# A change to a kernel

A Trainium2 kernel in raw Bass. Each change is traced through the code before it is run; then its result is given, and at the end why.

## The inputs

From the reference program:

~~~python
D_MODEL = 1024
BATCH = 1
SEQ = 256
DEPTH = 2
N_A = DEPTH // 2
N_B = DEPTH - N_A
H_A = 16
NOPE_A = 64
ROPE_A = 32
V_A = 64
Q_LORA = 768
KV_LORA = 256
WIDTH_A = H_A * V_A
QBLOCK = 128
H_B = 16
HD_B = 64
WIDTH_B = H_B * HD_B
MOBA_BLOCK = 256
MOBA_TOPK = 3
QCHUNK = 8
THETA = 10000.0
LN_EPS = 1e-5
RMS_EPS = 1e-6
ALPHA = (2 * DEPTH) ** 0.25
BETA = (8 * DEPTH) ** (-0.25)
DEPTH_2 = 1
EPS = 1e-6
GRID_W = 64
D_MIX = D_MODEL
GLA_HEADS = 4
GLA_DK = 64
GLA_DV = 128
GLA_KEY_WIDTH = GLA_HEADS * GLA_DK
GLA_WIDTH = GLA_HEADS * GLA_DV
GLA_GATE_RANK = 16
GLA_GATE_NORM = 16.0
GLA_CHUNK = 64
ATT_HEADS = 8
ATT_KV_HEADS = 2
ATT_HEAD_DIM = 64
ATT_WIDTH = ATT_HEADS * ATT_HEAD_DIM
ATT_KV_WIDTH = ATT_KV_HEADS * ATT_HEAD_DIM
Q_BLOCK = 128
ROPE_THETA = 10000.0
N_GROUPS = 8
EXPERTS_PER_GROUP = 8
N_EXPERTS = N_GROUPS * EXPERTS_PER_GROUP
TOP_K = 2
D_EXPERT = 512
MOE_BLOCK = 128
D_IN = 2336
_drawn_inputs = setup_inputs
def setup_inputs(seed=0):
    out = dict(first_inputs(seed))
    for name, value in second_inputs(seed + 1).items():
        if name != "x":
            out[name + "_2"] = value
    return out
def setup_inputs(seed=0):
    import zlib
    import numpy as np
    out = dict(_drawn_inputs(seed))
    spreads = {}
    factors = {'mla_q_norm': 8.0,
     'mla_kv_norm': 8.0,
     'gla_up_fwd_bias_2': 3.324,
     'gla_up_bwd_bias_2': 2.951,
     'gla_out_gain_2': 6.815,
     'q_norm_gain_2': 3.028,
     'k_norm_gain_2': 4.171,
     'att_out_gain_2': 3.177,
     'norm2_gain_2': 2.891,
     'b_group_2': 6.954,
     'b_expert_2': 8.0,
     'final_gain_2': 2.834}
    for name, (base, spread) in spreads.items():
        noise = np.random.default_rng([zlib.crc32(name.encode()), seed]).standard_normal(out[name].shape)
        drawn = base * np.exp(spread * noise) if base else spread * noise
        out[name] = __import__('jax').numpy.asarray(drawn.astype(out[name].dtype))
    for name, factor in factors.items():
        out[name] = (out[name] * factor).astype(out[name].dtype)
    return out
~~~

## The kernel

This version passes the check below. Parts that the changes do not touch are left out, as marked.

~~~python
from contextlib import ExitStack
import numpy as np
import concourse.bass as bass
from concourse import mybir
ALU = mybir.AluOpType
ACT = mybir.ActivationFunctionType
AX = mybir.AxisListType
F32 = mybir.dt.float32
F32R = mybir.dt.float32r
BF16 = mybir.dt.bfloat16
I32 = mybir.dt.int32
P = 128
D = 1024
SEQ = 256
TILES = SEQ // P
KD = D // P
# ... lines 17 to 20 left out
HD = 64
# ... lines 22 to 30 left out
QH, KVH = 8, 2
# ... lines 32 to 35 left out
GROUP = 4
# ... lines 37 to 39 left out
RING = 6
FRONT = 4
FRONT_SLOT = (4, 0, 2, 3)
SLOT = 4096
LAG = 2
BLOCKS = (
    [("mla_w_in", 8, a, n) for a, n in ((0, 512), (512, 512), (1024, 416), (1440, 320), (1760, 320))]
    + [("mla_w_uq", 6, 384 * b, 384) for b in range(4)]
    + [("mla_w_ukv", 2, 0, 2048)]
# ... lines 49 to 52 left out
    + [("w_in_2", 8, a, n) for a, n in ((1536, 416), (1952, 384), (0, 512), (512, 512), (1024, 512))]
    + [("w_out_2", 8, 512 * b, 512) for b in range(2)]
)
JOBS = []
for _name, _n, _tile_outer in (("mla_w_in", 5, 0), ("mla_w_uq", 4, 0), ("mla_w_ukv", 4, 0), ("mla_w_o", 2, 1),
                               ("moba_w_kv", 4, 0), ("moba_w_in", 4, 0), ("moba_w_o", 2, 1),
                               ("w_in_2", 5, 0), ("w_out_2", 2, 1)):
    if _name in ("moba_w_kv", "w_in_2"):
# ... lines 61 to 66 left out
JOB = {job: n for n, job in enumerate(JOBS)}
def block_of(job):
    name, b, _ = job
# ... lines 70 to 82 stand in the diff
_at = 0
for _n, (_name, _w) in enumerate((("mla", 4), ("ln0t0", 1), ("ln0t1", 1), ("ln1t0", 1), ("ln1t1", 1),
                                  ("norm1t0", 1), ("norm1t1", 1),
# ... lines 86 to 90 left out
GAIN_Q, GAIN_N1, GAIN_MIX, GAIN_N2, GAIN_ROWS = 0, 8, 16, 24, 32
# ... lines 92 to 129 left out
    at, out = 0, {}
# ... lines 131 to 134 left out
def build(nc, t):
    where, const_cols = const_layout()
    with ExitStack() as ctx:
        def sb(name, shape, dt=F32):
            return ctx.enter_context(nc.sbuf_tensor(name, shape, dt))
        def sem(name):
            return ctx.enter_context(nc.semaphore(name))
# ... lines 142 to 147 left out
        def shared(name, shape, at):
            return nc.alloc_sbuf_tensor_at(name, shape, F32R, offset=at)
# ... lines 150 to 152 left out
        ring = sb("ring", [P, RING, SLOT])
        ring_lo = shared("ring_lo", [P, RING, SLOT], ring_at)
# ... lines 155 to 157 left out
        xt = sb("xt", [P, KD, SEQ])
        xt_hi = shared("xt_hi", [P, KD, SEQ], xt_at)
        expert_area = nc.alloc_sbuf_tensor_at("expert_area", [P, KD * SEQ], F32, offset=xt_at)
        spare_at = aligned()
        spare = sb("spare", [P, 2, SLOT])
        def within_spare(name, shape, at, dt=F32):
# ... lines 164 to 168 left out
        xt_lo = within_spare("xt_lo", [P, KD, SEQ], SLOT, F32R)
        rope_g = within_spare("rope_g", [P, 4, 128], SLOT + 2048)
        z_in = within_spare("z_in", [P, TILES, 32], SLOT + 2560)
        ident_b = within_spare("ident_b", [P, P], SLOT + 2624, BF16)
        causal_b = within_spare("causal_b", [P, P], SLOT + 2688, BF16)
        wide = sb("wide", [P, TILES, D])
        val_at = aligned()
        val = sb("val", [P, TILES, D])
        stage_at = aligned()
        stage = sb("stage", [P, 4, 512])
        early_down = nc.alloc_sbuf_tensor_at("early_down", [P, SLOT], F32, offset=val_at)
        qk_at = aligned()
        qk = sb("qk", [P, 8192])
# ... lines 182 to 187 stand in the diff
        head_gain = tmp[:, 1, 0:2 * HD]
        gain_cols = sb("gain_cols", [P, GAIN_ROWS])
        var = sb("var", [P, RSQRT_COLS])
        rstd = sb("rstd", [P, RSQRT_COLS])
        power = sb("power", [P, 20])
        router_w = sb("router_w", [P, KD, NG + NE])
        router_b = sb("router_b", [P, NG + NE])
        pick_gain = sb("pick_gain", [P, KD])
# ... lines 196 to 217 left out
        gla_qk = stage[:, 0:2, :]
        decay = stage[:, 2:4, :]
        state = stage.rearrange("p n (a e) -> p n a e", a=2)
# ... lines 221 to 227 left out
        picked = expert_area[:, 0:1024].rearrange("p (c s) -> p c s", c=KD)
# ... lines 229 to 292 left out
        gqa_ready = sem("gqa_ready")
        decay_in_psum = sem("decay_in_psum")
# ... lines 295 to 306 left out
        gla_summed = sem("gla_summed")
# ... lines 308 to 316 left out
        first_gate_up_landed = [sem(f"first_gate_up_landed{i}") for i in range(GROUP)]
        first_down_landed = [sem(f"first_down_landed{i}") for i in range(GROUP)]
# ... lines 319 to 347 left out
        block = ctx.enter_context(nc.Block())
# ... lines 349 to 356 left out
        UNITS_G = QH * TILES
# ... lines 358 to 375 left out
        def slot_of(b):
            return FRONT_SLOT[b % FRONT]
        def hi_of(b, piece):
# ... lines 379 to 391 stand in the diff
        def quarter_signal(i):
            return quarter_landed[i] if i < 3 else block_landed[0]
        def split_ahead(b, n):
            return SPLIT[SPLIT.index(b) + n]
        def keys_of(kind, tile):
            return SEQ if kind == "g" else P * (tile + 1)
        @block.sync
        def _(sp):
            sp.dma_start(consts[:, 0:P], t["consts"][:, 0:P]).then_inc(ident_landed, 16)
            x_rows = t["x"].rearrange("b (t p) d -> p (b t) d", p=P)
            w_rows = t["mla_w_in"][0][:, 0:512].rearrange("(c p) n -> p c n", p=P)
            for i in range(4):
                if i < 2:
                    half = slice(512 * i, 512 * i + 512)
                    sp.dma_start(res[:, :, half], x_rows[:, :, half]).then_inc(x_landed[i], 16)
                sp.dma_start(quarter_of(i)[0].rearrange("p (c n) -> p c n", c=2),
                             w_rows[:, 2 * i:2 * i + 2, :]).then_inc(quarter_signal(i), 16)
            def load_small():
                rows = ((GAIN_Q, t["mla_q_norm"], 6), (6, t["mla_kv_norm"], 2), (GAIN_N1, t["norm1_gain_2"], 8),
                        (GAIN_MIX, t["gla_out_gain_2"], 1), (GAIN_MIX + 1, t["gla_out_gain_2"], 1),
                        (GAIN_MIX + 2, t["gla_out_gain_2"], 1), (GAIN_MIX + 3, t["gla_out_gain_2"], 1),
                        (GAIN_MIX + 4, t["att_out_gain_2"], 4),
                        (GAIN_N2, t["norm2_gain_2"], 8))
                for a, src, n in rows:
                    sp.dma_start(gain_rows[a:a + n, :], src[0].rearrange("(r p) -> r p", p=P)).then_inc(gains_landed, 16)
                for dst, src in ((router_b[:, 0:NG], t["b_group_2"]), (router_b[:, NG:], t["b_expert_2"]),
                                 (head_gain[:, 0:HD], t["q_norm_gain_2"]), (head_gain[:, HD:], t["k_norm_gain_2"])):
                    sp.dma_start(dst, src.to_broadcast([P, src.shape[1]])).then_inc(small_landed, 16)
                sp.dma_start(pick_gain[:], t["norm2_gain_2"][0].rearrange("(p c) -> p c", c=KD)).then_inc(
                    small_landed, 16)
            def load_router():
                for src, a, n in ((t["w_group_2"], 0, NG), (t["w_expert_2"], NG, NE)):
                    sp.dma_start(router_w[:, :, a:a + n], src[0].rearrange("(c p) n -> p c n", p=P)).then_inc(
                        router_landed, 16)
            for b, (name, kc, first, n) in enumerate(BLOCKS):
                if b == 0:
                    continue
                if b >= FRONT:
                    sp.wait_ge(proj_in_psum, LAST_JOB[b - FRONT] + 1)
                w = t[name]
                src = (w if name == "moba_w_kv" else w[0])[:, first:first + n].rearrange("(c p) n -> p c n", p=P)
                dst = ring[:, slot_of(b), 0:kc * n].rearrange("p (c n) -> p c n", c=kc)
                sp.dma_start(dst, src).then_inc(block_landed[b % FRONT], 16)
                if b == 13:
                    load_router()
                if b == 2:
                    load_small()
                    sp.dma_start(consts[:, P:], t["consts"][:, P:]).then_inc(consts_landed, 16)
            def gate_or_up(name, e, dst, signal):
                src = t[name][0, bass.ds(e, 1)].rearrange("e (p c) f -> p (e c f)", c=KD)
                sp.dma_start(dst, src).then_inc(signal, 16)
            def down(e, dst, signal):
                src = t["w_down_2"][0, bass.ds(e, 1)].rearrange("e (a p k) n -> p (e a) (k n)", a=2, k=2)
                sp.dma_start(dst.rearrange("p (a n) -> p a n", a=2), src).then_inc(signal, 16)
            def load_expert(e, parity, gate_up_free, down_free):
                gate_up_free()
                for k, name in enumerate(("w_gate_2", "w_up_2")):
                    gate_or_up(name, e, ring[:, 3 * parity + k, :], gate_up_landed[parity])
                down_free()
                down(e, ring[:, 5 - 3 * parity, :], down_landed[parity])
            def projected(name, b):
                sp.wait_ge(proj_in_psum, JOB[name, b, TILES - 1] + 1)
            def hidden_taken(count):
                return lambda: sp.wait_ge(hidden_in_psum, count)
            def down_taken(count):
                return lambda: sp.wait_ge(down_in_psum, count)
            def load_further_experts(first, rounds, before=0):
                with sp.Fori(0, rounds) as r:
                    for i in range(GROUP):
                        taken = before + first + GROUP * r + (GROUP - 1 + i)
                        load_expert(GROUP * r + (first + GROUP + i), i % 2, hidden_taken(taken), down_taken(taken))
            def load_last_expert():
                e = NE - 1
                gate_up = ring[:, 3:5, :].rearrange("p m (c f) -> p m c f", c=KD)
                hidden_taken(e - 1)()
                src = t["w_gate_2"][0, e].rearrange("(p c) f -> p c f", c=KD)
                sp.dma_start(gate_up[:, 0], src).then_inc(last_landed[0], 16)
                src = t["w_up_2"][0, e].rearrange("(p c) f -> p c f", c=KD)
                for half in range(2):
                    at = slice(4 * half, 4 * half + 4)
                    sp.dma_start(gate_up[:, 1, at], src[:, at]).then_inc(last_landed[half], 16)
                down_taken(e - 1)()
                src = t["w_down_2"][0, e].rearrange("(a p k) n -> a p (k n)", a=2, k=2)
                for half in range(2):
                    sp.dma_start(ring[:, 2, 2048 * half:2048 * half + 2048], src[half]).then_inc(
                        last_landed[2 + half], 16)
# ... lines 478 to 492 stand in the diff
                sp.wait_ge(gla_gated, 2)
# ... lines 494 to 502 stand in the diff
            gate_or_up("w_up_2", 4, ring[:, 1, :], gate_up_landed[0])
            down_taken(1)()
            down(3, ring[:, 2, :], first_down_landed[3])
            down_taken(2)()
            down(4, ring[:, 5, :], down_landed[0])
# ... lines 508 to 515 left out
            sp.wait_ge(routing_ready, 1)
            most = sp.value_load(largest[0:1, 0:1], min_val=0, max_val=SEQ)
            with sp.If(most > SLOTS):
                with sp.Fori(1, PASSES) as p:
# ... lines 520 to 522 left out
            for n in range(4):
                tile, half = n // 2, slice(512 * (n % 2), 512 * (n % 2) + 512)
                sp.wait_ge(out_ready, n + 1)
                sp.dma_start(t["out"][0, tile * P:(tile + 1) * P, half], wide[:, tile, half]).then_inc(out_stored, 16)
            sp.wait_ge(out_stored, 16 * 4)
        @block.gpsimd
# ... lines 529 to 563 left out
        @block.scalar
        def _(act):
            def split_first(i):
                w, _, hi = quarter_of(i)
                act.wait_ge(quarter_signal(i), 16)
                nc.scalar.copy(hi, w).then_inc(hi_ready, 1)
# ... lines 570 to 588 left out
            def squares(src, column, spare=tmp[:, 0, :]):
                return nc.scalar.activation(spare[:, 0:src.shape[-1]], src, ACT.Square,
# ... lines 591 to 596 left out
            def split_hi(b, piece, chunks=range(4)):
                k, w, _, hi = piece_of(b, piece)
                if piece == 0 and chunks[0] == 0:
                    act.wait_ge(block_landed[b % FRONT], 16 * (b // FRONT + 1))
# ... lines 601 to 613 stand in the diff
                for job in jobs:
                    if ahead is not None:
                        pieces = (job[2],) if ahead == 1 else range(2) if job[2] == 0 else ()
                        for piece in pieces:
                            split_hi(split_ahead(block_of(job), ahead), piece)
# ... lines 619 to 634 left out
            for n, job in enumerate([("mla_w_uq", b, tile) for b in range(4) for tile in range(TILES)]):
# ... lines 636 to 638 left out
                nc.scalar.mul(stage[:, n % 4, 0:384], src[:, 0:384], SCALE_A).then_inc(proj_in_sbuf, 1)
            for n, job in enumerate([("mla_w_ukv", b, tile) for b in range(4) for tile in range(TILES)]):
                if n == 0:
                    act.wait_ge(key_rope_placed, 1)
                if n in (2, 3, 5, 6):
                    split_hi(block_of(("mla_w_o", n // 4, 0)), (n - 2) % 3)
# ... lines 645 to 648 left out
                nc.scalar.copy(stage[:, n % 4, 0:4 * QKD].rearrange("p (h d) -> p h d", h=4)[:, :, 0:NOPE],
# ... lines 650 to 654 left out
            def head_squares(u):
                v = var[:, RSQRT["gla"][1]:RSQRT["gla"][1] + 4 * TILES]
                if u == 4:
                    act.wait_ge(gla_summed, 2)
# ... lines 659 to 661 left out
                tile = {14: 0, UNITS_G: 1}.get(u)
# ... lines 663 to 665 left out
                    nc.scalar.activation(tmp[:, 0, 512 * tile:512 * tile + 512], wide[:, tile, 512:1024],
                                         ACT.Square, accum_out=var[:, column:column + 1]).then_inc(att_squared, 1)
            def softmax_units(kind, units):
# ... lines 669 to 674 stand in the diff
                    keys = keys_of(kind, unit_of(kind, u)[1])
                    act.wait_ge(max_done, n + 1)
                    if u >= 4:
# ... lines 678 to 683 left out
            def stream_squares(n, tile, spare=tmp[:, 0, :]):
                act.wait_ge(res_ready, n + tile + 1)
                squares(res[:, tile, :], 16 + n + tile, spare).then_inc(sumsq_done, 1)
                act.wait_ge(sumsq_done, n + tile + 1)
            def split_whole(b):
                for piece in range(2):
                    split_hi(b, piece)
# ... lines 691 to 696 left out
            split_whole(block_of(("moba_w_kv", 0, 0)))
            act.wait_ge(out_in_psum, OUT0["a"] + 4)
            split_whole(block_of(("moba_w_kv", 1, 0)))
            def take_heads(job, index, scale=1.0):
                nc.scalar.mul(stage[:, index, :], start_job(job)[:], scale).then_inc(proj_in_sbuf, 1)
# ... lines 702 to 707 left out
            split_whole(block_of(("moba_w_kv", 2, 0)))
            take_heads(("moba_w_kv", 0, 1), 1)
            split_whole(block_of(("moba_w_kv", 3, 0)))
# ... lines 711 to 714 left out
            for n, (b, tile) in enumerate([(b, tile) for b in range(2) for tile in range(TILES)]):
                if n == 0:
                    split_whole(block_of(("moba_w_in", 2, 0)))
                src = start_job(("moba_w_in", b, tile))
                nc.scalar.mul(stage[:, n, :], src[:], SCALE_B).then_inc(proj_in_sbuf, 1)
            for b, tile in [(b, tile) for b in (2, 3) for tile in range(TILES)]:
                if (b, tile) == (2, 0):
                    split_whole(block_of(("moba_w_in", 3, 0)))
                if (b, tile) == (3, 0):
                    split_whole(block_of(("moba_w_o", 0, 0)))
                    act.wait_ge(tr_in_psum, TR["q_b"] + 4)
                    split_whole(block_of(("moba_w_o", 1, 0)))
# ... lines 727 to 741 left out
            def take_att(b, tile):
                r = norm1(tile)
                src = start_job(("w_in_2", b, tile))
                if b == 0:
                    nc.scalar.mul(z_in[:, tile, :], src[:, 0:32], r)
                    nc.scalar.mul(att_q[:, tile, 0:384], src[:, 32:416], r).then_inc(proj_in_sbuf, 1)
                else:
                    nc.scalar.mul(att_q[:, tile, 384:512], src[:, 0:128], r)
                    nc.scalar.mul(att_kv[:, tile, :], src[:, 128:384], r).then_inc(proj_in_sbuf, 1)
# ... lines 751 to 757 left out
            split_whole(block_of(("w_in_2", 2, 0)))
            take_att(0, 1)
            take_att(1, 1)
            split_whole(block_of(("w_in_2", 3, 0)))
            for tile in range(TILES):
                act.wait_ge(decay_in_psum, 2)
# ... lines 764 to 767 left out
            for tile in range(TILES):
                src = start_job(("w_in_2", 2, tile))
                act.wait_ge(query_scale, tile + 1)
                nc.scalar.mul(gla_qk[:, tile, 0:GW], src[:, 0:GW], q_scale[:, tile:tile + 1])
                nc.scalar.mul(gla_qk[:, tile, GW:512], src[:, GW:512], norm1(tile)).then_inc(proj_in_sbuf, 1)
            for tile in range(TILES):
# ... lines 774 to 783 left out
                if tile == 1:
                    split_hi(block_of(("w_in_2", 4, 0)), 1)
                src = start_job(("w_in_2", 3, tile))
                nc.scalar.mul(val[:, tile, 0:512], src[:], norm1(tile)).then_inc(proj_in_sbuf, 1)
                if tile == 0:
                    split_hi(block_of(("w_in_2", 4, 0)), 0)
            for tile in range(TILES):
# ... lines 791 to 796 stand in the diff
            softmax_units("g", UNITS_G)
            head_squares(UNITS_G)
            act.wait_ge(gla_gated, 2)
            load_row(final_row, t["final_gain_2"], row_landed)
            for tile in range(TILES):
                act.wait_ge(proj_in_sbuf, JOB["w_out_2", 1, tile] + 1)
# ... lines 803 to 805 left out
                nc.scalar.mul(routed[:, tile].rearrange("p c k -> p k c"),
                              res[:, tile, :].rearrange("p (k c) -> p k c", c=KD), rstd[:, a:a + 1]).then_inc(
# ... lines 808 to 845 left out
        @block.vector
        def _(dve):
# ... lines 848 to 862 left out
            def drain(dst, gain=None, rows=P, width=512):
                n = tr[0]
                dve.wait_ge(tr_in_psum, n + 1)
                src = tr_bank[n % 2][0:rows, 0:width]
                src = src.rearrange("p (c s) -> p c s", s=P)
                if gain is None:
                    ins = nc.vector.tensor_copy(dst, src)
                else:
                    blocks = width // P
                    ins = nc.vector.tensor_tensor(dst, src, gain.rearrange("p (c a) -> p c a", a=1).to_broadcast(
# ... lines 873 to 875 left out
            def drain_split(tile, halves=range(2)):
                for half in halves:
                    n = tr[0]
                    dve.wait_ge(tr_in_psum, n + 1)
                    src = tr_bank[n % 2][:].rearrange("p (c s) -> p c s", s=P)
                    at = (slice(None), slice(4 * half, 4 * half + 4), slice(tile * P, tile * P + P))
                    link(nc.vector.tensor_copy(xt_hi[at], src))
                    nc.vector.tensor_tensor(xt_lo[at], src, xt_hi[at].bitcast(F32), ALU.subtract).then_inc(
                        tr_in_sbuf, 1)
                    tr[0] += 1
# ... lines 886 to 893 left out
                    tr[0] += 1
            def split_lo(b, pieces=(0, 1), chunks=range(4)):
                for piece in pieces:
# ... lines 897 to 910 stand in the diff
            def drain_xt(gains=None, tiles=range(TILES)):
                for tile in tiles:
                    for half in range(2):
                        g = None if gains is None else gain_cols[:, gains + 4 * half:gains + 4 * half + 4]
                        drain(xt[:, 4 * half:4 * half + 4, tile * P:tile * P + P], g)
            for half in range(2):
# ... lines 917 to 923 left out
                for i in (2 * half, 2 * half + 1):
                    w, lo, hi = quarter_of(i)
                    dve.wait_ge(hi_ready, i + 1)
                    nc.vector.tensor_tensor(lo, w, hi.bitcast(F32), ALU.subtract).then_inc(split_ready, 1)
            split_lo(1)
            dve.wait_ge(tr_in_psum, TR["gains"] + 1)
            nc.vector.tensor_copy(gain_cols[:], tr_bank[0][:, 0:GAIN_ROWS]).then_inc(tr_in_sbuf, 1)
# ... lines 931 to 948 left out
            split_lo(2)
# ... lines 950 to 962 left out
            split_lo(3)
            split_lo(4)
# ... lines 965 to 983 left out
            drain_xt(GAIN_Q)
            def q_a_rope(n):
                b, tile = n // TILES, n % TILES
                dve.wait_ge(proj_in_sbuf, JOB["mla_w_uq", b, tile] + 1)
# ... lines 988 to 990 left out
            def heads_out(dst, n, per, rows):
                b, tile = n // TILES, n % TILES
                drain(dst[0:rows, per * b:per * b + per, tile * P:tile * P + P], rows=rows, width=per * P)
# ... lines 994 to 1010 left out
            def attention(kind, units, depth, beside=()):
                for u in range(units + depth + 1):
                    if u < units:
                        n = UNIT0[kind] + u
                        dve.wait_ge(scores_in_psum, n + 1)
                        nc.vector.tensor_reduce(neg_max[:, n:n + 1],
                                                score_bank_of(kind, u)[:, 0:keys_of(kind, unit_of(kind, u)[1])],
                                                AX.X, ALU.max, negate=True).then_inc(max_done, 1)
                    m = u - depth
                    if 0 <= m < units:
                        keys = keys_of(kind, unit_of(kind, m)[1])
                        drain(probs_t[:, m % 2, 0:keys].rearrange("p (c s) -> p c s", s=P), width=keys)
                    if u in beside:
                        beside[u]()
                    m = u - depth - 1
                    if m >= 0 and m % 8 == 7:
                        k = m // 8
                        sums = row_sum[:, UNIT0[kind] + m - 7:UNIT0[kind] + m + 1]
                        inv = inverse[:, 8 * (k % 2):8 * (k % 2) + 8]
                        dve.wait_ge(probs_done, UNIT0[kind] + m + 1)
                        link(nc.vector.reciprocal(inv, sums))
                        dve.wait_ge(out_in_psum, OUT0[kind] + k + 1)
                        tile, group = (k, 1) if kind == "g" else (k // 2, k % 2)
                        nc.vector.tensor_tensor(
                            wide[:, tile, 512 * group:512 * group + 512].rearrange("p (h d) -> p h d", h=8),
                            out_bank[k % 2][:].rearrange("p (h d) -> p h d", h=8),
                            inv.rearrange("p (h a) -> p h a", a=1).to_broadcast([P, 8, HD]), ALU.mult).then_inc(
                                out_drained, 1)
            out_blocks = [block_of(("mla_w_o", b, 0)) for b in range(2)]
            attention("a", UNITS_A, 3, {
                18: lambda: drain_split(0, [0]), 23: lambda: drain_split(0, [1]), 31: lambda: drain_split(1, [0]),
# ... lines 1042 to 1073 left out
            def output_side(layer, name, first, second):
                add_half(name, 0, 0).then_inc(proj_in_sbuf, 1)
                drain_split(1, [1])
# ... lines 1077 to 1089 left out
            def rope_b(x, tile, heads, cos, sin, swap, n):
# ... lines 1091 to 1098 left out
                width = heads * HD
# ... lines 1100 to 1145 left out
            nc.vector.tensor_tensor(router_w[:], router_w[:], gain_cols[:, GAIN_N2:GAIN_N2 + KD].rearrange(
                "p (c a) -> p c a", a=1).to_broadcast([P, KD, NG + NE]), ALU.mult).then_inc(router_scaled, 1)
# ... lines 1148 to 1153 left out
            attention("b", UNITS_B, 3, {
                18: lambda: drain_split(0, [0]), 23: lambda: drain_split(0, [1]), 31: lambda: drain_split(1, [0]),
# ... lines 1156 to 1160 left out
            output_side(1, "moba_w_o", lambda: None, block_of(("w_in_2", 1, 0)))
            ask_norm1(1)
            split_lo(block_of(("w_in_2", 2, 0)))
# ... lines 1164 to 1168 left out
            for tile in range(TILES):
                drain(z_t[0:32, tile * P:tile * P + P].rearrange("p (c s) -> p c s", s=P), rows=32, width=P)
            dve.wait_ge(proj_in_sbuf, JOB["w_in_2", 1, 1] + 1)
# ... lines 1172 to 1179 left out
            split_lo(block_of(("w_in_2", 3, 0)))
# ... lines 1181 to 1186 left out
            for tile in range(TILES):
                at = slice(HD * tile, HD * tile + HD)
                for x, heads, first, k in ((att_q[:, tile, :], QH, 0, 0), (att_kv[:, tile, 0:128], KVH, QH, 2)):
                    x3 = x.rearrange("p (h d) -> p h d", h=heads)
                    link(nc.vector.tensor_tensor(x3, x3, r[:, 10 * tile + first:10 * tile + first + heads].rearrange(
# ... lines 1192 to 1198 left out
                last.then_inc(gqa_ready, 1)
# ... lines 1200 to 1202 left out
            for n, (tile, way) in enumerate([(i, j) for i in range(TILES) for j in range(2)]):
# ... lines 1204 to 1210 left out
                if way == 1:
                    split_lo(block_of(("w_in_2", 4, 0)), (tile,))
            for tile in range(TILES):
                drain(q_g[:, :, tile * P:tile * P + P])
# ... lines 1215 to 1220 stand in the diff
                dst = state_of(way, step)
                dve.wait_ge(kv_in_psum, n + 1)
                if step == 0:
# ... lines 1224 to 1232 left out
            for tile in range(TILES):
                for way in range(2):
                    mask = const("cum_fwd" if way == 0 else "cum_bwd")[:, P:2 * P].bitcast(I32)
                    for odd in range(2):
                        dve.wait_ge(gla_scores, 4 * tile + 2 * way + odd + 1)
                        if tile:
                            dve.wait_ge(gla_intra, tile)
                        dst = masked[:, way, :].rearrange("p (a o s) -> p a o s", a=2, o=2)[:, :, odd, :]
                        src = intra_bank[2 * way + odd][:, 0:2 * P].rearrange("p (a s) -> p a s", a=2)
# ... lines 1242 to 1247 stand in the diff
                    o = wide[:, tile, 0:512].rearrange("p (a o e) -> p a o e", a=2, o=2)[:, :, odd, :]
                    last = nc.vector.tensor_tensor(o, o, out_bank[odd][:, 0:256].rearrange("p (a e) -> p a e", a=2),
                                                   ALU.add)
                last.then_inc(gla_summed, 1)
            dve.wait_ge(gla_summed, 2)
            def gla_variance():
# ... lines 1254 to 1256 left out
            def att_variance(tile):
                v = variances(f"att{tile}")
                dve.wait_ge(att_squared, tile + 1)
                ask(f"att{tile}", nc.vector.tensor_scalar(v, v, 1 / 512, RMS_EPS, ALU.mult, ALU.add))
# ... lines 1261 to 1271 stand in the diff
                dve.wait_ge(proj_in_psum, n + 1)
                nc.vector.tensor_tensor(res[:, tile, at], res[:, tile, at], proj_bank[n % 2][:], ALU.add).then_inc(
                    proj_in_sbuf, 1)
# ... lines 1275 to 1459 left out
        def _(pe):
# ... lines 1461 to 1473 left out
            def project(job, between=()):
                n = JOB[job]
                name, part, tile = job
                b = block_of(job)
                _, kc, _, width = BLOCKS[b]
                w = ring[:, slot_of(b), 0:kc * width].rearrange("p (c n) -> p c n", c=kc)
                if name == "mla_w_ukv":
                    w = w[:, :, 512 * part:512 * part + 512]
                    width = 512
                if b not in landed:
                    landed.add(b)
                    pe.wait_ge(block_landed[b % FRONT], 16 * (b // FRONT + 1))
                if n >= 2:
                    pe.wait_ge(proj_in_sbuf, n - 1)
                first = 6 if name == "mla_w_ukv" else 0
                for c in range(kc):
                    if c in between:
                        between[c]()
                    last = nc.tensor.matmul(proj_bank[n % 2][:, 0:width], xt[:, first + c, tile * P:tile * P + P],
                                            w[:, c, :], start=(c == 0), stop=(c == kc - 1))
                last.then_inc(proj_in_psum, 1)
            def project_piece(job, piece, chunks=range(4)):
                n = JOB[job]
                tile, b = job[2], block_of(job)
                k, _, lo, hi = piece_of(b, piece)
                lo, hi = (a.rearrange("p (c n) -> p c n", c=4) for a in (lo, hi))
                dst = proj_bank[n % 2][:, 0:BLOCKS[b][3]]
                pe.wait_ge(split_ready, k + 1)
                if piece == 0 and chunks[0] == 0:
                    pe.wait_ge(proj_in_sbuf, n - 1)
                for c in chunks:
                    at = (slice(None), 4 * piece + c, slice(tile * P, tile * P + P))
                    for x, w in ((xt_hi, hi), (xt_hi, lo), (xt_lo, hi)):
                        last = nc.tensor.matmul(dst, x[at], w[:, c, :], start=(piece == 0 and c == 0 and w is hi and
                                                                               x is xt_hi),
                                                stop=(piece == 1 and c == 3 and x is xt_lo))
                if piece == 1 and chunks[-1] == 3:
                    last.then_inc(proj_in_psum, 1)
            def project_whole(job):
                for piece in range(2):
                    project_piece(job, piece)
# ... lines 1515 to 1520 left out
            def attention(kind, units, depth, scores, values, beside):
                for u in range(units + depth + 1):
                    if u < units:
                        n = UNIT0[kind] + u
                        h, tile = unit_of(kind, u)
                        keys = keys_of(kind, tile)
                        dst = score_bank_of(kind, u)
                        if u >= 4:
                            pe.wait_ge(probs_done, UNIT0[kind] + score_bank_before(kind, u) + 1)
                        lhs, rhs = scores(h, tile, keys)
                        causal = kind != "g"
                        last = nc.tensor.matmul(dst[:, 0:keys], lhs, rhs, start=True, stop=not causal)
                        if causal:
                            last = nc.tensor.matmul(dst[:, keys - P:keys], ident_b[:], causal_b[:],
                                                    start=False, stop=True)
                        last.then_inc(scores_in_psum, 1)
                    m = u - depth
                    if 0 <= m < units:
                        pe.wait_ge(probs_done, UNIT0[kind] + m + 1)
                        transposes([probs[:, m % 4, P * k:P * k + P]
                                    for k in range(keys_of(kind, unit_of(kind, m)[1]) // P)])
                    if u in beside:
                        beside[u]()
                    m = u - depth - 1
                    if m >= 0:
                        h, tile = unit_of(kind, m)
                        pe.wait_ge(tr_in_sbuf, tr_of_unit(kind, m) + 1)
                        if m % 8 == 0 and m >= 16:
                            pe.wait_ge(out_drained, OUT0[kind] + m // 8 - 1)
                        blocks = keys_of(kind, tile) // P
                        for k in range(blocks):
                            last = nc.tensor.matmul(out_bank[m // 8 % 2][:, HD * (h % 8):HD * (h % 8) + HD],
                                                    probs_t[:, m % 2, P * k:P * k + P], values(h, k),
                                                    start=(k == 0), stop=(k == blocks - 1))
                        if m % 8 == 7:
                            last.then_inc(out_in_psum, 1)
# ... lines 1557 to 1561 left out
            def first_quarter(i):
                _, lo, hi = (a.rearrange("p (c n) -> p c n", c=2) for a in quarter_of(i))
# ... lines 1564 to 1596 left out
            for n in range(8 + LAG):
                if n < 8:
                    project(("mla_w_ukv", n // TILES, n % TILES))
                if n >= LAG:
                    m = n - LAG
                    pe.wait_ge(proj_in_sbuf, JOB["mla_w_ukv", m // TILES, m % TILES] + 1)
                    transposes(staged_heads(m, QKD))
            xt_ready()
            pe.wait_ge(proj_in_sbuf, JOB["mla_w_ukv", 3, 1] + 1)
# ... lines 1606 to 1671 left out
            for tile in range(TILES):
                pe.wait_ge(proj_in_sbuf, JOB["w_in_2", 0, tile] + 1)
# ... lines 1674 to 1676 left out
            for tile in range(TILES):
                nc.tensor.matmul(out_bank[tile][:], z_t[0:33, tile * P:tile * P + P], up_w, start=True,
                                 stop=True).then_inc(decay_in_psum, 1)
# ... lines 1680 to 1696 left out
            for tile in range(TILES):
                pe.wait_ge(proj_in_sbuf, JOB["w_in_2", 2, tile] + 1)
# ... lines 1699 to 1703 left out
            for tile in range(TILES):
                pe.wait_ge(gqa_ready, tile + 1)
# ... lines 1706 to 1708 left out
            def chunk_sums(n):
# ... lines 1710 to 1712 left out
                if n == 0:
                    pe.wait_ge(gla_operands, 4)
                    pe.wait_ge(proj_in_sbuf, JOB["w_in_2", 3, 1] + 1)
# ... lines 1716 to 1742 left out
            for piece in range(2):
                project_piece(("w_in_2", 4, 1), piece)
                chunk_scores(2 * piece)
                chunk_scores(2 * piece + 1)
            for tile in range(TILES):
# ... lines 1748 to 1750 left out
                if tile:
                    pe.wait_ge(gla_summed, tile)
                for h in range(GH):
                    pair, odd = h // 2, h % 2
                    rows = slice(GDK * odd, GDK * odd + GDK)
                    for j in range(2):
                        chunk = 2 * tile + j
                        ways = [(0, chunk - 1)] * (chunk > 0) + [(1, NCHUNK - 2 - chunk)] * (chunk < NCHUNK - 1)
                        for k, (way, step) in enumerate(ways):
# ... lines 1760 to 1766 left out
                pe.wait_ge(proj_in_sbuf, JOB["w_in_2", 4, tile] + 1)
# ... lines 1768 to 1774 left out
            def scores_g(h, tile, keys):
                if tile == 0 and h == 2:
                    pe.wait_ge(gla_copied, 2)
                if tile == 0 and h == 4:
                    pe.wait_ge(gla_summed, 2)
# ... lines 1780 to 1786 left out
            attention("g", UNITS_G, 3, scores_g,
                      lambda h, k: att_kv[:, k, 128 + HD * (h // (QH // KVH)):128 + HD * (h // (QH // KVH)) + HD],
                      {18: lambda: mixed_g_transposed(0)})
            def stream_transposed(tile, half):
                pe.wait_ge(proj_in_sbuf, JOB["w_out_2", half, tile] + 1)
                transpose_rows(res, tile, half)
            def router(tile, chunks):
                xt_ready()
                for c in chunks:
                    last = nc.tensor.matmul(logit_bank[tile][:, 0:NG + NE], xt[:, c, 0:P], router_w[:, c, :],
                                            start=(c == 0), stop=(c == KD - 1))
# ... lines 1798 to 1811 stand in the diff
            pe.wait_ge(mask_ready, 1)
            nc.tensor.matmul(rank_bank[0][:, 0:NE], const("tri"), chosen[:, 0, :], start=True, stop=True).then_inc(
                ranks_in_psum, 1)
            nc.tensor.matmul(rank_bank[1][:, 0:NE], const("ones"), chosen[:, 0, :], start=True, stop=False)
# ... lines 1816 to 1823 left out
            def pick_tokens(n):
                pe.wait_ge(onehot_ready, 3 * n + 2)
                for c in range(KD):
# ... lines 1827 to 1836 left out
            def gate_and_up(i, gate_up, chunks):
                both = gate_up.rearrange("p m (c a q k) -> p m c a k q", c=KD, a=2, k=2)
                for c in chunks:
                    for j in range(4):
                        last = nc.tensor.matmul(bank[2][SLOTS * j:SLOTS * j + SLOTS, 0:256],
                                                picked[:, c, SLOTS * i:SLOTS * i + SLOTS],
                                                both[:, :, c, j // 2, j % 2, :], start=(c == 0),
                                                stop=(c == KD - 1))
                if c == KD - 1:
# ... lines 1846 to 1850 left out
            def down(down_w, chunks):
                w = down_w.rearrange("p (k d) -> p k d", k=4)
                for k in chunks:
                    for j in range(4):
                        last = nc.tensor.matmul(bank[4][SLOTS * j:SLOTS * j + SLOTS, 0:256],
                                                hidden_t[:, SLOTS * k:SLOTS * k + SLOTS],
                                                w[:, k, 256 * j:256 * j + 256], start=(k == 0), stop=(k == 3))
                if k == 3:
                    last.then_inc(down_in_psum, 1)
# ... lines 1860 to 1862 left out
            def expert(n, i, first=False, unsignalled=0):
                x = GROUP * n + i
                gate_up, down_w = ring[:, 3 * (i % 2):3 * (i % 2) + 2, :], ring[:, 5 - 3 * (i % 2), :]
# ... lines 1866 to 1868 left out
                if first:
                    pe.wait_ge(first_gate_up_landed[i], 32)
# ... lines 1871 to 1874 left out
                if first:
                    pe.wait_ge(first_down_landed[i], 16)
# ... lines 1877 to 1965 left out
~~~

## The check

Each version is built for the chip and then run in the instruction-level simulator with its race detector on. The run must end, and the outputs must be finite and agree with the reference within bounds. A version can fail by a data race, a semaphore race, a deadlock, NaN or inf, wrong values, a read of memory that it has not written, or a refusal by the build. The simulator fills memory that was never written with NaN and refuses most reads of bytes that still belong to an earlier tile. The race detector takes semaphore waits and drains, with what follows from them, as order. Queue order serves between TensorE's matmuls and transposes, except in the row-tile case below; on another engine it does not order a compute instruction's write after an earlier compute instruction's read, whatever the distance. It also counts as data races, when nothing orders them, two engines on one PSUM bank and 32-partition quadrant, reads included; two matmuls from different row tiles of one tiling mode into one bank and quadrant; and two Pool instructions in which different Q7 cores both read or both write the same 16 partitions, the cores being counted from each operand's start partition. A wait on an engine's compute instruction covers its earlier compute instructions. Most reads of SBUF or PSUM bytes last written under another tensor's name are refused, padding included.

## Change 1, to the kernel above

~~~diff
--- before.py
+++ after.py
@@ -70,13 +70,14 @@
     first = min(i for i, x in enumerate(BLOCKS) if x[0] == name)
     return first if name == "mla_w_ukv" else first + b
 LAST_JOB = [max(n for n, job in enumerate(JOBS) if block_of(job) == b) for b in range(len(BLOCKS))]
-SPLIT = [n for n, block in enumerate(BLOCKS) if block[0] not in ("mla_w_uq", "mla_w_ukv", "w_out_2")]
+SPLIT = [n for n, block in enumerate(BLOCKS) if block[0] not in ("mla_w_uq", "mla_w_ukv")]
 HI_AREA = dict(zip(SPLIT, ("ring5", "ring1", "heads", "ring5", "ring1",
                            "ring5", "ring1",
                            "heads", "values", "ring5", "ring1",
                            "heads", "ring5", "ring1", "ring5",
                            "ring1", "stage",
-                           "ring5", "values", "ring1", "ring5", "ring1")))
+                           "ring5", "values", "ring1", "ring5", "ring1",
+                           "ring5", "early")))
 MIXED_AT = {18: (0, 0), 23: (0, 1), 31: (1, 0)}
 KV_ORDER = [(way, step) for step in range(SEQ // 64 - 1) for way in range(2)]
 RSQRT = {}
@@ -182,6 +183,7 @@
         heads_hi = [shared(f"heads_hi{n}", [P, SLOT // 2], qk_at + 4 * (4096 * n + 2048)) for n in range(2)]
         values_hi = [shared(f"values_hi{n}", [P, SLOT // 2], at) for n, at in enumerate((qk_at, val_at))]
         stage_hi = [shared(f"stage_hi{n}", [P, SLOT // 2], at) for n, at in enumerate((qk_at + 4 * 6144, stage_at))]
+        early_hi = [shared(f"early_hi{n}", [P, SLOT // 2], val_at + 8192 * n) for n in range(2)]
         tmp = sb("tmp", [P, 2, 1024])
         small = sb("small", [P, 512])
         gain_rows = probs[0:GAIN_ROWS, 0, 0:P]
@@ -379,13 +381,16 @@
             width, area = BLOCKS[b][3], HI_AREA[b]
             if area == "heads":
                 return heads_hi[piece][:, 0:4 * width]
-            if area in ("values", "stage"):
-                return (values_hi if area == "values" else stage_hi)[piece][:, 0:4 * width]
+            if area in ("values", "stage", "early"):
+                return {"values": values_hi, "stage": stage_hi, "early": early_hi}[area][piece][:, 0:4 * width]
             return ring_lo[:, int(area[4:]), 4 * width * piece:4 * width * (piece + 1)]
         def piece_of(b, piece):
             k, width = 2 * SPLIT.index(b) + piece + 2, BLOCKS[b][3]
             at = slice(4 * width * piece, 4 * width * (piece + 1))
             return k, ring[:, slot_of(b), at], ring_lo[:, slot_of(b), at], hi_of(b, piece)
+        def gain_of(b, piece, c):
+            first = {"w_in_2": GAIN_N1, "w_out_2": GAIN_MIX}[BLOCKS[b][0]]
+            return gain_cols[:, first + 4 * piece + c:first + 4 * piece + c + 1]
         def quarter_of(i):
             at = slice(1024 * i, 1024 * i + 1024)
             return ring[:, slot_of(0), at], ring_lo[:, slot_of(0), at], ring_lo[:, 5, at]
@@ -478,15 +483,10 @@
             def load_first_experts():
                 projected("w_in_2", 3)
                 gate_or_up("w_gate_2", 0, ring[:, 0, :], first_gate_up_landed[0])
-                down(1, ring[:, 5, :], first_down_landed[1])
                 projected("w_in_2", 4)
                 gate_or_up("w_up_2", 0, ring[:, 1, :], first_gate_up_landed[0])
                 down(0, ring[:, 2, :], first_down_landed[0])
-                sp.wait_ge(decay_in_psum, 2)
-                sp.wait_ge(gqa_ready, 2)
-                gate_or_up("w_up_2", 3, spare[:, 1, :], first_gate_up_landed[3])
                 sp.wait_ge(gla_summed, 2)
-                down(2, early_down[:], first_down_landed[2])
                 gate_or_up("w_up_2", 1, extra[:, 1, :], first_gate_up_landed[1])
                 sp.wait_ge(scores_in_psum, UNIT0["g"] + UNITS_G)
                 gate_or_up("w_gate_2", 1, extra[:, 0, :], first_gate_up_landed[1])
@@ -494,9 +494,12 @@
                 sp.wait_ge(out_in_psum, OUT0["g"] + TILES)
                 gate_or_up("w_gate_2", 3, spare[:, 0, :], first_gate_up_landed[3])
                 projected("w_out_2", 0)
+                down(1, ring[:, 5, :], first_down_landed[1])
                 gate_or_up("w_gate_2", 2, ring[:, 3, :], first_gate_up_landed[2])
                 projected("w_out_2", 1)
                 gate_or_up("w_up_2", 2, ring[:, 4, :], first_gate_up_landed[2])
+                down(2, early_down[:], first_down_landed[2])
+                gate_or_up("w_up_2", 3, spare[:, 1, :], first_gate_up_landed[3])
             load_first_experts()
             hidden_taken(1)()
             gate_or_up("w_gate_2", 4, ring[:, 0, :], gate_up_landed[0])
@@ -601,13 +604,12 @@
                     earlier = [x for x in SPLIT if x < b and HI_AREA[x] == HI_AREA[b]]
                     if earlier:
                         act.wait_ge(proj_in_psum, LAST_JOB[earlier[-1]] + 1)
-                if BLOCKS[b][0] != "w_in_2":
+                if BLOCKS[b][0] not in ("w_in_2", "w_out_2"):
                     last = nc.scalar.copy(hi, w)
                 else:
                     n = BLOCKS[b][3]
                     for c in chunks:
-                        gain = gain_cols[:, GAIN_N1 + 4 * piece + c:GAIN_N1 + 4 * piece + c + 1]
-                        last = nc.scalar.mul(hi[:, n * c:n * c + n], w[:, n * c:n * c + n], gain)
+                        last = nc.scalar.mul(hi[:, n * c:n * c + n], w[:, n * c:n * c + n], gain_of(b, piece, c))
                 if chunks[-1] == 3:
                     last.then_inc(hi_ready, 1)
             def drained(jobs, ahead=None):
@@ -669,6 +671,10 @@
                 for u in range(units):
                     if kind == "g":
                         head_squares(u)
+                    if kind == "g" and 6 <= u < 14:
+                        if u == 6:
+                            act.wait_ge(gla_summed, 2)
+                        split_hi(block_of(("w_out_2", 1, 0)), (u - 6) // 4, ((u - 6) % 4,))
                     if kind == "b" and 24 <= u < 28:
                         split_hi(block_of(("w_in_2", 0, 0)), (u - 24) // 2, range(2 * (u % 2), 2 * (u % 2) + 2))
                     n = UNIT0[kind] + u
@@ -791,6 +797,7 @@
                 src = start_job(("w_in_2", 4, tile))
                 nc.scalar.activation(gate[:, tile, 0:512], src[:], ACT.Silu, scale=norm1(tile)).then_inc(
                     proj_in_sbuf, 1)
+            split_whole(block_of(("w_out_2", 0, 0)))
             for tile in range(TILES):
                 act.wait_ge(gla_intra, tile + 1)
                 nc.scalar.copy(wide[:, tile, 0:512], proj_bank[tile][:]).then_inc(gla_copied, 1)
@@ -897,14 +904,13 @@
                     k, w, lo, hi = piece_of(b, piece)
                     dve.wait_ge(hi_ready, k + 1)
                     n = BLOCKS[b][3]
-                    if BLOCKS[b][0] != "w_in_2":
+                    if BLOCKS[b][0] not in ("w_in_2", "w_out_2"):
                         at = slice(n * chunks[0], n * (chunks[-1] + 1))
                         last = nc.vector.tensor_tensor(lo[:, at], w[:, at], hi[:, at].bitcast(F32), ALU.subtract)
                     else:
                         for c in chunks:
-                            gain = gain_cols[:, GAIN_N1 + 4 * piece + c:GAIN_N1 + 4 * piece + c + 1]
                             at = slice(n * c, n * c + n)
-                            last = nc.vector.scalar_tensor_tensor(lo[:, at], w[:, at], gain, hi[:, at].bitcast(F32),
+                            last = nc.vector.scalar_tensor_tensor(lo[:, at], w[:, at], gain_of(b, piece, c), hi[:, at].bitcast(F32),
                                                                   ALU.mult, ALU.subtract)
                     if chunks[-1] == 3:
                         last.then_inc(split_ready, 1)
@@ -1215,6 +1221,7 @@
             for tile in range(TILES):
                 drain(k_g[:, :, tile * P:tile * P + P], width=2 * P)
             dve.wait_ge(gla_operands, 4)
+            out_block = block_of(("w_out_2", 0, 0))
             for n, (way, step) in enumerate(KV_ORDER):
                 chunk = step if way == 0 else NCHUNK - 1 - step
                 src = score_bank[chunk % 2][:].rearrange("p (a e) -> p a e", a=2)
@@ -1242,6 +1249,8 @@
                         for pair in range(2):
                             last = nc.vector.copy_predicated(dst[:, pair, :], mask, src[:, pair, :])
                         last.then_inc(gla_masked, 1)
+                if tile == 0:
+                    split_lo(out_block, (0,))
                 dve.wait_ge(gla_copied, tile + 1)
                 dve.wait_ge(gla_inter, tile + 1)
                 for odd in range(2):
@@ -1261,11 +1270,21 @@
             def att_scaled(tile):
                 nc.vector.tensor_scalar(wide[:, tile, 512:1024], wide[:, tile, 512:1024], rsqrt(f"att{tile}"), None,
                                         ALU.mult).then_inc(mixed_ready, 1)
-            attention("g", UNITS_G, 3, {9: gla_variance, 15: lambda: att_variance(0), 17: lambda: att_scaled(0),
-                                        18: lambda: drain_xt(GAIN_MIX, [0])})
+            attention("g", UNITS_G, 3, {9: gla_variance, 15: lambda: att_variance(0), 17: lambda: (att_scaled(0), split_lo(out_block + 1, (1,), (2,))),
+                                        18: lambda: (split_lo(out_block + 1, (1,), (3,)), drain_split(0)),
+                                        2: lambda: split_lo(out_block, (1,), (0,)),
+                                        3: lambda: split_lo(out_block, (1,), (1,)),
+                                        4: lambda: split_lo(out_block, (1,), (2,)),
+                                        5: lambda: split_lo(out_block, (1,), (3,)),
+                                        10: lambda: split_lo(out_block + 1, (0,), (0,)),
+                                        11: lambda: split_lo(out_block + 1, (0,), (1,)),
+                                        12: lambda: split_lo(out_block + 1, (0,), (2,)),
+                                        13: lambda: split_lo(out_block + 1, (0,), (3,)),
+                                        14: lambda: split_lo(out_block + 1, (1,), (0,)),
+                                        16: lambda: split_lo(out_block + 1, (1,), (1,))})
             att_variance(1)
             att_scaled(1)
-            drain_xt(GAIN_MIX, [1])
+            drain_split(1)
             def add_output(tile, half):
                 n = JOB["w_out_2", half, tile]
                 at = slice(512 * half, 512 * half + 512)
@@ -1798,14 +1817,22 @@
                 if c == KD - 1:
                     last.then_inc(logits_in_psum, 1)
             xt_ready()
-            project(("w_out_2", 0, 0))
+            project_whole(("w_out_2", 0, 0))
             mixed_g_transposed(1)
-            project(("w_out_2", 1, 0))
+            project_whole(("w_out_2", 1, 0))
             xt_ready()
             pe.wait_ge(router_scaled, 1)
-            project(("w_out_2", 0, 1), {2: lambda: (stream_transposed(0, 0), stream_transposed(0, 1)),
-                                        6: lambda: router(0, range(KD))})
-            project(("w_out_2", 1, 1), {6: lambda: stream_transposed(1, 0)})
+            project_piece(("w_out_2", 0, 1), 0, (0, 1))
+            stream_transposed(0, 0)
+            stream_transposed(0, 1)
+            project_piece(("w_out_2", 0, 1), 0, (2, 3))
+            project_piece(("w_out_2", 0, 1), 1, (0, 1))
+            router(0, range(KD))
+            project_piece(("w_out_2", 0, 1), 1, (2, 3))
+            project_piece(("w_out_2", 1, 1), 0)
+            project_piece(("w_out_2", 1, 1), 1, (0, 1))
+            stream_transposed(1, 0)
+            project_piece(("w_out_2", 1, 1), 1, (2, 3))
             router(1, range(4))
             stream_transposed(1, 1)
             router(1, range(4, KD))
~~~

### Trace

1. The diff, in its order.
- `SPLIT` and `HI_AREA` take in the two w_out_2 blocks, with areas "ring5" and "early".
- `early_hi` is two F32R views at val_at and val_at+8192. `hi_of` serves them and `gain_of` picks a gain column.
- SP: down(1), down(2) and w_up of expert 3 move to later points. The waits on `decay_in_psum` and `gqa_ready` go.
- ACT: gain-scaled hi halves, block 0 of w_out_2 before the GLA copies, block 1 in units 6 to 13.
- DVE: lo halves in the GLA loop and in attention "g". `drain_split` replaces `drain_xt(GAIN_MIX)`.
- PE: `project_whole` and `project_piece` replace `project`.

2. Indices. The blocks are 5 + 4 + 1, then by the JOBS counts 2 + 4 + 4 + 2, then 5 + 2, so w_in_2 is 22 to 26 and w_out_2 is 27 and 28. The old SPLIT had 5+2+4+4+2+5 = 22 members and the old area list has 22 names. Now both have 24, so `zip` drops none. Block 27 has index 22, k = 46 and 47; block 28 has k = 48 and 49. Slots: 27 % 4 = 3 gives slot 3, and 28 % 4 = 0 gives slot 4.

3. Do the new areas fit? `early_hi[0]` spans 8192 bytes, the whole of `val` (2*1024*4). `early_hi[1]` spans the next 8192, the whole of `stage` (4*512*4). `early_down` already covers the same 16384 bytes. Width 512 gives 4*512 = 2048 columns, the full view. No space is added.

4. Ring 5 for block 27. Is an older tenant still read? Block 25 has its hi there. `earlier[-1]` is 25, and ACT waits `proj_in_psum` for LAST_JOB[25]+1, after PE's last read of it. The old down(1) DMA into `ring[:, 5, :]` now follows `projected("w_out_2", 0)`, which waits for job (0, 1). The jobs run (0,0), (1,0), (0,1), (1,1), so that is the last reader of block 27. Slot 3 is freed by the same wait, slot 4 by `projected("w_out_2", 1)`.

5. "early" has no earlier namesake, so `split_hi` waits there only on `block_landed`. Could `val` or `stage` still be live under ACT's write? ACT runs `act.wait_ge(gla_summed, 2)` at u == 6 first. DVE makes the second increment after `dve.wait_ge(gla_inter, tile + 1)` and `gla_copied`, hence after PE's reads of `val`, the state and the query and key tiles. The old code let a DMA overwrite these bytes after exactly `gla_summed` 2. The DMA now comes after job (1, 1), the last reader of `early_hi`. Closed.

6. ACT count. Units 6 to 9 give piece 0, chunks 0 to 3; units 10 to 13 give piece 1. `chunks[-1] == 3` holds at u = 9 and 13, so `hi_ready` rises to 49 and 50 there, after 47 and 48 from `split_whole` of block 27. An increment on the last copy covers the earlier chunk copies on that engine.

7. DVE count. Block 27 piece 0 runs after the masks of tile 0, whose wait is 47; piece 1 runs at u = 2 to 5, wait 48. Block 28 piece 0 runs at u = 10 to 13, wait 49; piece 1 at u = 14, 16, 17, 18, wait 50. `split_ready` rises at each chunk 3, to 47, 48, 49, 50 in that order. PE waits k+1, so it meets the right increments. The lo overwrites w in place, chunk by chunk: chunk c reads w at c, not yet overwritten, and ACT's read is over by `hi_ready`.

8. Can DVE and ACT block each other? At tile 0 DVE waits for ACT's `split_whole(27)`, which follows `start_job(("w_in_2", 4, tile))`. PE emits `project_piece(("w_in_2", 4, 1), 1)` before chunk_scores(2), and DVE has finished the tile-0 masks before it waits, so a PE wait on those masks is met. At u = 10 DVE needs ACT's unit 9 split, which comes before unit 9's own max wait and needs unit 8's exp. If that exp waits for unit 4's transpose, PE does it in trip 7, needing drains DVE made by trip 5 (two transpose banks). At u = 14 it needs the split before exp 13: exp 12, unit 8's transpose in PE trip 11, and unit 7's drain, done in DVE trip 10. No cycle.

9. `drain_split` at u = 18. PE order is unit 15's transposes, then `mixed_g_transposed(0)`. DVE's trip 18 drains m = 15, splits chunk 3, then drains two halves. The counts keep step, since each half advances `tr[0]` and `tr_in_sbuf` once, as `drain` does over two halves. `att_scaled(0)` stays at 17, before it.

10. Is xt_lo's memory free? It is the first 2048 columns of `spare[:, 1, :]`. The old kernel loaded w_up of expert 3 over the whole slot after `gqa_ready`, so nothing else there was needed later. That load now follows `projected("w_out_2", 1)`, after PE's last xt_lo read. The removed waits guarded only this load; PE itself waits `gqa_ready` and produces `decay_in_psum` before the w_out_2 jobs, so the new wait implies both.

11. Names: PE reads `xt_hi`, `xt_lo` and the hi and lo views, each written under those names. The stream drains for the router go to `xt` columns 0:P, per `xt[:, c, 0:P]`, while job (0, 1) reads `xt_hi` columns 128 to 255. Columns 0 to 127 were last read by job (1, 0), earlier on PE than the stream transposes DVE waits for.

12. Accumulation. `start` is set only at piece 0, c 0, hi with hi, `stop` at piece 1, c 3. Transposes and router matmuls come between in their own banks, at the old c = 2 and c = 6 points. Only piece 0 with chunk 0 waits `proj_in_sbuf` n-1, protecting bank n % 2. Per the Trainium skill's PSUM page, a `first_mm` clears bits over a whole bank; each projection holds its own bank, so the open sum survives.

13. Values. Before, the gain multiplied xt by column GAIN_MIX + 4*half + c. Now w's chunk 4*piece + c is scaled by the same column, and lo = w*gain - hi. The gain is applied once. hi*hi + hi*lo + lo*hi matches the w_in_2 method.

14. Legality. `scalar_tensor_tensor` takes two SBUF tensors and an SBUF pointer, all from partition 0, so the quadrant hazard of the Trainium skill's VectorE page does not arise. ACT's scale is a [128, 1] pointer.

15. The riskiest access is ACT's write of `early_hi` over `val` and `stage`; `act.wait_ge(gla_summed, 2)` closes it. Left-out lines of `xt_ready` and `transposes` bear on the tail but keep their counts. No fault was found, so a pass is expected.

Verdict before the run: it passes the check (chance of passing: 84 in 100).

### Result

The version passed the check. It also gave the right result on a Trainium2 chip.

## Why change 1 passed

A near version deadlocked:

~~~text
DeadlockException: Deadlock detected!
simulate(): machine quiescent with 40 timeline(s) still parked — deadlock:
  core 0 I-1033: parked on SemWait { wait: SyncWait { sync_type: semaphore, id: 134, ant_name: Some("max_done"), wait_mode: sem_ge_imm, wait_value: Some(73), wait_reg: None }, receive_overhead_ns: 4 }
  core 0 I-158: parked on SemWait { wait: SyncWait { sync_type: semaphore, id: 133, ant_name: Some("scores_in_psum"), wait_mode: sem_ge_imm, wait_value: Some(80), wait_reg: None }, receive_overhead_ns: 0 }
[cut]
~~~

From that version to this one:

~~~diff
--- before.py
+++ after.py
@@ -1271,18 +1271,16 @@
                 nc.vector.tensor_scalar(wide[:, tile, 512:1024], wide[:, tile, 512:1024], rsqrt(f"att{tile}"), None,
                                         ALU.mult).then_inc(mixed_ready, 1)
-            attention("g", UNITS_G, 3, {9: gla_variance, 15: lambda: att_variance(0), 17: lambda: att_scaled(0),
-                                        18: lambda: drain_split(0),
+            attention("g", UNITS_G, 3, {9: gla_variance, 15: lambda: att_variance(0), 17: lambda: (att_scaled(0), split_lo(out_block + 1, (1,), (2,))),
+                                        18: lambda: (split_lo(out_block + 1, (1,), (3,)), drain_split(0)),
                                         2: lambda: split_lo(out_block, (1,), (0,)),
                                         3: lambda: split_lo(out_block, (1,), (1,)),
                                         4: lambda: split_lo(out_block, (1,), (2,)),
                                         5: lambda: split_lo(out_block, (1,), (3,)),
-                                        7: lambda: split_lo(out_block + 1, (0,), (0,)),
-                                        8: lambda: split_lo(out_block + 1, (0,), (1,)),
-                                        10: lambda: split_lo(out_block + 1, (0,), (2,)),
-                                        11: lambda: split_lo(out_block + 1, (0,), (3,)),
-                                        12: lambda: split_lo(out_block + 1, (1,), (0,)),
-                                        13: lambda: split_lo(out_block + 1, (1,), (1,)),
-                                        14: lambda: split_lo(out_block + 1, (1,), (2,)),
-                                        16: lambda: split_lo(out_block + 1, (1,), (3,))})
+                                        10: lambda: split_lo(out_block + 1, (0,), (0,)),
+                                        11: lambda: split_lo(out_block + 1, (0,), (1,)),
+                                        12: lambda: split_lo(out_block + 1, (0,), (2,)),
+                                        13: lambda: split_lo(out_block + 1, (0,), (3,)),
+                                        14: lambda: split_lo(out_block + 1, (1,), (0,)),
+                                        16: lambda: split_lo(out_block + 1, (1,), (1,))})
             att_variance(1)
             att_scaled(1)
~~~

The easiest place to break was the point at which DVE first waits for the hi half of the second w_out_2 block. `dve.wait_ge(hi_ready, k + 1)` needs 49 there. ACT raises it only at its unit 9, just before that unit's own `act.wait_ge(max_done, n + 1)`, so ACT must first get through unit 8, which needs DVE's maximum of unit 8.

DVE computes that maximum in its trip 8. The passing version places the first wait in trip 10: `10: lambda: split_lo(out_block + 1, (0,), (0,))`. By then the maxima of units 0 to 10 are out. Piece 1 needs 50, raised at ACT unit 13; DVE asks in trip 14.

The near version asks in trip 7: `7: lambda: split_lo(out_block + 1, (0,), (0,))`. DVE has given the maxima only up to unit 7. The parked `max_done` 73 is 64 + 8 + 1, ACT's unit 8. `scores_in_psum` 80 is 64 + 16, likely SP's wait for all scores. DVE's own wait is likely in the cut part.

The rule comes from the code: each engine runs its stream in order, so a wait must not precede that engine's own step which the awaited signal needs.

The trace in hindsight. The forecast was right. Step 8 decided it: it placed the `hi_ready` increment before "unit 9's own max wait" and found unit 8 enough for DVE's trip 10. That is the spot where the near version locks.

The counts 47 to 50, slots 3 and 4, and the 16384 bytes recount.

Steps 5, 8, 9 and 10 rest partly on left-out lines: the increment of `gla_inter`, the body of `transposes`, `mixed_g_transposed`, and the other tenants of `spare`. The pass settles those doubts for the checker, among them the write of `early_hi` over `val` and `stage`. The chip run gave the right result.

To carry over. When work that waits on another engine is put inside a software-pipelined loop, find the trip in which that engine raises the signal and which of this engine's own per-trip results it must have first; the wait must come after the step that gives them.
